# A change to a kernel

A Trainium2 kernel in raw Bass. Each change is traced through the code before it is run; then its result is given, and at the end why.

## The inputs

From the reference program:

~~~python
D_MODEL = 1024
BATCH = 1
SEQ = 1024
DEPTH = 2
DEC_BATCH = 8
DEC_SEQ = 1
PAST_LEN = 4096
PAGE_SIZE = 128
HEAD_DIM = 64
N_Q_HEADS = 8
N_KV_HEADS = 2
Q_PER_KV = N_Q_HEADS // N_KV_HEADS
ATTN_DIM = N_Q_HEADS * HEAD_DIM
KV_DIM = N_KV_HEADS * HEAD_DIM
CONV_GROUPS = 8
CONV_DIM = CONV_GROUPS * HEAD_DIM
MIX_DIM = ATTN_DIM + CONV_DIM
IN_DIM = ATTN_DIM + 2 * KV_DIM + 3 * CONV_DIM
WINDOW = 128
ATTN_BLOCK = 128
CONV_K = 3
ROPE_THETA = 10000.0
N_GROUPS = 4
EXPERTS_PER_GROUP = 8
N_EXPERTS = N_GROUPS * EXPERTS_PER_GROUP
TOP_K = 2
D_EXPERT = 512
MOE_BLOCK = 256
LN_EPS = 1e-5
DEEPNORM_ALPHA = (2 * DEPTH) ** 0.25
DEEPNORM_BETA = (8 * DEPTH) ** -0.25
kernel_name = 'hymba_swa_sinkconv_hmoe_step'
_drawn_inputs = setup_inputs
def setup_inputs(seed: int = 0) -> dict:
    key = jax.random.key(seed)
    ks = jax.random.split(key, 20)
    def nrm(k, shape, scale):
        return jax.random.normal(k, shape, jnp.float32) * scale
    buf = min(WINDOW, PAST_LEN)
    return {
        'x_prompt': nrm(ks[0], (BATCH, SEQ, D_MODEL), 1.0),
        'x_sample': nrm(ks[1], (DEC_BATCH, DEC_SEQ, D_MODEL), 1.0),
        'cache_k_win': nrm(ks[2], (DEPTH, DEC_BATCH, buf, N_KV_HEADS, HEAD_DIM), 1.0),
        'cache_v_win': nrm(ks[3], (DEPTH, DEC_BATCH, buf, N_KV_HEADS, HEAD_DIM), 1.0),
        'state_conv': nrm(ks[4], (DEPTH, DEC_BATCH, CONV_K - 1, CONV_DIM), 1.0),
        'w_in': nrm(ks[5], (DEPTH, D_MODEL, IN_DIM), D_MODEL ** -0.5),
        'w_o': nrm(ks[6], (DEPTH, MIX_DIM, D_MODEL), MIX_DIM ** -0.5 * DEEPNORM_BETA),
        'attn_sinks': nrm(ks[7], (DEPTH, N_Q_HEADS), 0.5),
        'conv_w': nrm(ks[8], (DEPTH, CONV_K, CONV_DIM), CONV_K ** -0.5),
        'ln1_g': 1.0 + nrm(ks[9], (DEPTH, D_MODEL), 0.02),
        'ln1_b': nrm(ks[10], (DEPTH, D_MODEL), 0.02),
        'w_router_group': nrm(ks[11], (DEPTH, D_MODEL, N_GROUPS), D_MODEL ** -0.5),
        'b_router_group': nrm(ks[12], (DEPTH, N_GROUPS), 0.01),
        'w_router_expert': nrm(ks[13], (DEPTH, D_MODEL, N_EXPERTS), D_MODEL ** -0.5),
        'b_router_expert': nrm(ks[14], (DEPTH, N_EXPERTS), 0.01),
        'w_gate': nrm(ks[15], (DEPTH, N_EXPERTS, D_MODEL, D_EXPERT), D_MODEL ** -0.5),
        'w_up': nrm(ks[16], (DEPTH, N_EXPERTS, D_MODEL, D_EXPERT), D_MODEL ** -0.5),
        'w_down': nrm(ks[17], (DEPTH, N_EXPERTS, D_EXPERT, D_MODEL), D_EXPERT ** -0.5 * DEEPNORM_BETA),
        'ln2_g': 1.0 + nrm(ks[18], (DEPTH, D_MODEL), 0.02),
        'ln2_b': nrm(ks[19], (DEPTH, D_MODEL), 0.02),
    }
def setup_inputs(seed=0):
    import zlib
    import numpy as np
    out = dict(_drawn_inputs(seed))
    spreads = {}
    factors = {'attn_sinks': 42.527, 'b_router_expert': 16.948, 'b_router_group': 8.0}
    for name, (base, spread) in spreads.items():
        noise = np.random.default_rng([zlib.crc32(name.encode()), seed]).standard_normal(out[name].shape)
        drawn = base * np.exp(spread * noise) if base else spread * noise
        out[name] = __import__('jax').numpy.asarray(drawn.astype(out[name].dtype))
    for name, factor in factors.items():
        out[name] = (out[name] * factor).astype(out[name].dtype)
    return out
~~~

## The kernel

This version passes the check below. Parts that the changes do not touch are left out, as marked.

~~~python
from contextlib import ExitStack, contextmanager
import numpy as np
import concourse.bass as bass
from concourse import mybir
F32 = mybir.dt.float32
I32 = mybir.dt.int32
ALU = mybir.AluOpType
ACT = mybir.ActivationFunctionType
AX = mybir.AxisListType
P = 128
DM = 1024
KD = DM // P
DEPTH = 2
SEQ = 1024
NS = 8
T = SEQ + NS
NB = SEQ // P
NT = NB + 1
# ... lines 19 to 21 left out
NE = NG * NE_G
# ... lines 23 to 30 left out
FIRST = 2
WIDE = 18
NPAIR = NE - WIDE
HALF = P // 2
# ... lines 35 to 42 stand in the diff
SKIP = 1 << 20
PAST = 4096
def settle(eng, passed):
    eng.sem_inc(passed, 1)
class Steps:
    def __init__(self, eng, sem, passed=None):
        self.eng, self.sem, self.base, self.n, self.passed = eng, sem, 0, 0, passed
    def mark(self, ins):
        ins.then_inc(self.sem, 1)
        self.n += 1
    def wait(self):
        self.eng.wait_ge(self.sem, self.base + self.n)
        if self.passed is not None:
            settle(self.eng, self.passed)
    def link(self, ins):
        self.mark(ins)
        self.wait()
    @contextmanager
    def loop(self, count, per):
        base, n = self.base, self.n
        if self.passed is not None:
            settle(self.eng, self.passed)
        with self.eng.Fori(0, count) as i:
            self.base, self.n = base + n + i * per, 0
            yield i
            assert self.n == per, self.n
        self.base, self.n = base, n + count * per
def build(nc, a):
    ctx = ExitStack()
    with ctx:
        def sb(name, shape, dt=F32):
            return ctx.enter_context(nc.sbuf_tensor(name, shape, dt))
        def sem(name):
            return ctx.enter_context(nc.semaphore(name))
        def ds(i, n):
            return bass.ds(i, n)
        ident = sb("ident", [P, P])
# ... lines 80 to 97 left out
        lnp = sb("lnp", [P, 4, DM])
        mhalf = sb("mhalf", [P, 1])
# ... lines 100 to 112 left out
        stat = sb("stat", [P, 12])
        mv = sb("mv", [P, 2, 2])
        rstd = sb("rstd", [P, 2, 2])
        sm = sb("sm", [P, 2, 5, QPK])
        rl = sb("rl", [P, NH])
        smp = sb("smp", [64, 8])
# ... lines 119 to 125 stand in the diff
            if len(shape) == 2:
                return v.rearrange("p (a b) -> p a b", a=shape[0])
            if len(shape) == 4:
                return v.rearrange("p (a b c d) -> p a b c d", a=shape[0], b=shape[1], c=shape[2])
            if len(shape) == 3:
                return v.rearrange("p (a b c) -> p a b c", a=shape[0], b=shape[1])
            return v
        xT = at(0, KD, T)
        zT = at(8256, 6, T)
        gT = at(14448, CG, T)
        wring = at(18576, 3, DM)
# ... lines 137 to 170 left out
        wd = (at(16448, FD, DM), at(20544, FD, DM))
        xg = at(24656, 2, DM)
        xg_by_row = [xg[:, n].rearrange("t (p k) -> t k p", k=KD) for n in range(2)]
        xgT = at(26704, 2, KD, P)
        sg = at(28752, FD * P)
# ... lines 176 to 190 stand in the diff
            "x1_out0", "x1_out1", "x1t_mm", "x1t_a", "x1t_d", "rt_mm", "lg_ev", "lnp_in", "smp_in",
            "smp_q", "smp_s", "smp_max", "smp_p", "smp_n", "smp_t", "smp_pt", "smp_o", "smp_sel", "smp_ot", "smp_mix",
# ... lines 193 to 223 stand in the diff
                eng.sem_inc(s[n], BASE)
        @block.sync
        def _(sp):
            raise_to_base(sp, "sync")
# ... lines 228 to 238 left out
            def x_tile(t, slot, rows):
                sp.dma_start(x2[0:rows, slot], a["x_all"][ds(t * P, rows), :]).then_inc(s[f"xin{slot}"], 16)
            sp.dma_start(ident[:], a["c_ident"]).then_inc(s["ident_in"], 16)
            x_tile(0, 0, P)
            x_tile(1, 1, P)
            settle(sp, s["sp_passed"])
            with sp.Fori(0, 3) as i:
                for slot in range(2):
                    sp.wait_ge(s["xt_mm"], BASE + 2 * i + slot + 3)
                    x_tile(2 * i + slot + 2, slot, P)
            sp.wait_ge(s["xt_mm"], BASE + 7 + 2)
            x_tile(8, 0, NS)
            def w_tile(c, slot):
                sp.wait_ge(s["proj_mm"], BASE + c * NCH)
                settle(sp, s["sp_passed"])
                sp.dma_start(wring[:, slot], a["w_in"][c]).then_inc(s[f"w_in{slot}"], 16)
            for slot in range(3):
                sp.dma_start(wring[:, slot], a["w_in"][slot]).then_inc(s[f"w_in{slot}"], 16)
            for dst, src in consts:
# ... lines 258 to 264 stand in the diff
                sp.dma_start(lnp[:].rearrange("p a d -> p (a d)"), a["ln"][l].partition_broadcast(P)
                             ).then_inc(s["lnp_in"], 16)
                sp.dma_start(kTs[:, :, 0:P], a["cache_kT"][l]).then_inc(s["smp_in"], 16)
                sp.dma_start(vS, a["cache_v"][l].rearrange("b s d -> s b d")).then_inc(s["smp_in"], 16)
                sp.dma_start(wo, a["w_o"][l].rearrange("(k p) n -> p k n", p=P)).then_inc(s["wo_in"], 16)
                settle(sp, s["sp_passed"])
                with sp.Fori(0, NTILE // 3 - 1) as i:
                    for slot in range(3):
                        w_tile(NTILE * l + 3 * i + slot + 3, slot)
                def res_in(b, slot, rows, after):
                    sp.wait_ge(s["ln_add"], BASE + after)
                    settle(sp, s["sp_passed"])
                    sp.dma_start(xres[0:rows, slot], a["y_all"][l, ds(b * P, rows), :]
                                 ).then_inc(s[f"xr_in{slot}"], 16)
                def x1_out(b, slot, rows):
                    sp.wait_ge(s["x1_ready"], BASE + NT * l + b + 1)
                    settle(sp, s["sp_passed"])
                    sp.dma_start(a["xs1"][ds(b * P, rows), :], x1[0:rows, slot]).then_inc(s[f"x1_out{slot}"], 16)
                sp.wait_ge(s["copied"], BASE + 16)
                sp.wait_ge(s["conv_done"], BASE + (l + 1) * CG)
                sp.wait_ge(s["stage_done"], BASE + NB * l + 1)
# ... lines 286 to 294 left out
                sp.wait_ge(s["stage_done"], BASE + NB * (l + 1))
                settle(sp, s["sp_passed"])
                sp.dma_start(a["o_kp"][l], zT[:, 0, SEQ - P:SEQ]).then_inc(s["small_out"], 16)
                sp.dma_start(a["o_vp"][l], zT[:, 5, SEQ - P:SEQ]).then_inc(s["small_out"], 16)
                sp.dma_start(a["o_ks"][l], kTs[:, :, 1:P + 1]).then_inc(s["small_out"], 16)
                sp.dma_start(a["o_vs"][l, :, 0:P - 1, :].rearrange("b s d -> s b d"), vS[1:P]
                             ).then_inc(s["small_out"], 16)
                sp.dma_start(a["o_vs"][l, :, P - 1, :], vnew).then_inc(s["small_out"], 16)
# ... lines 303 to 316 left out
                sp.wait_ge(s["small_out"], BASE + 16 * 7 * (l + 1))
                settle(sp, s["sp_passed"])
                sp.wait_ge(s["gate_staged"], BASE + NT * (l + 1))
# ... lines 320 to 328 left out
                settle(sp, s["sp_passed"])
                sp.wait_ge(s["x1_out1"], BASE + 16 * 4 * (l + 1))
                settle(sp, s["sp_passed"])
# ... lines 332 to 334 left out
                def ranked_in(n, slot, col):
                    e = sp.value_load(order[0:1, ds(col, 1)], min_val=0, max_val=NE - 1)
                    gate_up_in(n, slot, e)
                    down_in(n, slot, e)
                sp.wait_ge(s["idx_ready"], BASE + l + 1)
                settle(sp, s["sp_passed"])
                with sp.Fori(0, NPAIR) as i:
                    ranked_in(2 * i + 2, 0, i + FIRST)
# ... lines 343 to 348 stand in the diff
                    sp.wait_ge(s["dn_mm"], BASE + NE * (l + 1) + 2)
                    settle(sp, s["sp_passed"])
                    with sp.Fori(0, OVER) as o:
                        sp.wait_ge(s["ov_dn"], BASE + OVER * l + o)
                        settle(sp, s["sp_passed"])
                        e = sp.value_load(over[0:1, ds(o, 1)], min_val=0, max_val=NE - 1)
                        for dst, w in ((wg[0], "w_gate"), (wu[0], "w_up")):
                            sp.dma_start(dst, a[w][l, e].rearrange("(p k) f -> p k f", p=P)
                                         ).then_inc(s["ov_w"], 16)
                        sp.dma_start(wd[0], a["w_down"][l, e].rearrange("(k p) f -> p k f", p=P)
                                     ).then_inc(s["ov_w"], 16)
                with sp.Else():
# ... lines 361 to 400 stand in the diff
            raise_to_base(pe, "tensor")
            mm = nc.tensor.matmul
            tr = nc.tensor.transpose
            pe.sem_inc(s["xt_mm"], 2)
            pe.sem_inc(s["proj_mm"], 6)
            pe.sem_inc(s["wo_mm"], 2)
            pe.sem_inc(s["gu_mm"], 4)
# ... lines 408 to 433 stand in the diff
                        pe.wait_ge(s["act_ev"], BASE + (l * NTILE + c) * NCH + ch + 1)
                        for k in range(KD):
                            last = mm(ps[:, 3 * half + ch, 0:CH], wring[:, slot, k * P:(k + 1) * P],
                                      xT[:, k, ch * CH:(ch + 1) * CH], start=(k == 0), stop=(k == KD - 1))
                        last.then_inc(s["proj_mm"], 1)
                def rotate(r):
                    for ch in range(NCH):
                        i = NCH * r + ch
                        pe.wait_ge(s["act_ev"], BASE + (l * NTILE + r) * NCH + ch + 1 + 6)
                        pe.wait_ge(s["rot_used"], BASE + 15 * l + max(i - 1, 0))
                        mm(ps[:, 6 + i % 2, 0:CH], rotm[:], ztmp[:, r % 2, ch * CH:(ch + 1) * CH],
                           start=True, stop=True).then_inc(s["rot_mm"], 1)
                for c in range(6):
                    project(c, c % 3, c % 2, c // 3)
                    if c == 0:
                        pe.wait_ge(s["const_in"], BASE + 16 * N_CONST)
                        pe.wait_ge(s["init"], BASE + 6)
# ... lines 451 to 457 left out
                pe.wait_ge(s["lnp_in"], BASE + 16 * (l + 1))
                def values_transposed(b):
                    pe.wait_ge(s["stage_done"], BASE + NB * l + b + 1)
                    pe.wait_ge(s["o_norm"], BASE + NB * l + b)
                    tr(ps[:, 4, 0:P], vs, ident[:]).then_inc(s["v_t"], 1)
                    pe.wait_ge(s["pt_ev"], BASE + 2 * (NB * l + b))
# ... lines 464 to 678 left out
                with pe.If(pe.value_load(over[0:1, OVER:OVER + 1], min_val=0, max_val=OVER) > 0):
# ... lines 680 to 682 left out
                    with pe.Fori(0, OVER) as o:
                        n = OVER * l + o
                        pe.wait_ge(s["ov_xin"], BASE + n + 1)
# ... lines 686 to 688 left out
                        pe.wait_ge(s["ov_xa"], BASE + n + 1)
                        pe.wait_ge(s["ov_w"], BASE + 48 * (n + 1))
# ... lines 691 to 700 left out
                                          start=(f == 0), stop=(f == FD - 1))
                        last.then_inc(s["ov_dn"], 1)
                with pe.Else():
                    pe.sem_inc(s["ov_xt"], OVER)
# ... lines 705 to 716 stand in the diff
            act.sem_inc(s["xt_a"], 2)
            act.sem_inc(s["act_ev"], 6)
            def xt_evict(g, slot, col, rows):
                act.wait_ge(s["xt_mm"], BASE + g + 3)
                nc.scalar.copy(xT[:, 0:4, ds(col, rows)],
                               ps[:, 2 * slot, :].rearrange("p (k t) -> p k t", k=4)[:, :, 0:rows]
                               ).then_inc(s["xt_a"], 1)
            def xt_tiles(g0):
                with act.Fori(0, 4) as i:
                    for slot in range(2):
                        xt_evict(g0 + 2 * i + slot, slot, (2 * i + slot) * P, P)
                xt_evict(g0 + 8, 0, SEQ, NS)
            xt_tiles(0)
            with act.Fori(0, DEPTH) as l:
                def evict(c, half, dst):
                    for ch in range(NCH):
                        n = (l * NTILE + c) * NCH + ch
                        act.wait_ge(s["proj_mm"], BASE + n + 1 + 6)
                        nc.scalar.copy(dst[:, ch * CH:(ch + 1) * CH], ps[:, 3 * half + ch, 0:CH]
                                       ).then_inc(s["act_ev"], 1)
                for c in range(5):
                    act.wait_ge(s["rot_mm"], BASE + 15 * l + max(c - 1, 0) * NCH)
                    act.wait_ge(s["cos_done"], BASE + 15 * l + max(c - 1, 0) * NCH)
                    evict(c, c % 2, ztmp[:, c % 2])
                evict(5, 1, zT[:, 5])
                with act.Fori(0, CG // 2) as i:
                    for n in range(6):
                        if n % 3 == 0:
                            act.wait_ge(s["conv_done"], BASE + CG * l + 2 * i + n // 3)
                        evict(6 + 6 * i + n, n % 2, (cbuf, hbuf, bbuf)[n % 3])
                def softmax(b):
                    n = NB * l + b
                    for h in range(NKV):
# ... lines 750 to 753 left out
                        nc.scalar.activation(sm[:, h, 4], sm[:, h, 2], ACT.Exp).then_inc(s["p_ready"], 1)
# ... lines 755 to 762 left out
                def normed(b, rows):
                    m = NT * l + b
                    act.wait_ge(s["ln_rstd"], BASE + m + 1)
                    nc.scalar.activation(t1[0:rows], t1[0:rows], ACT.Identity, bias=rstd[0:rows, 0, 1:2],
                                         scale=rstd[0:rows, 0, 0:1]).then_inc(s["ln_hat"], 1)
# ... lines 768 to 811 left out
                def silu(e, rows):
                    n = NE * l + e
                    for q in range(2):
                        act.wait_ge(s["gu_mm"], BASE + 2 * n + q + 1 + 4)
                        act.wait_ge(s["h_ready"], BASE + 2 * n + q - 1)
                        src = ps[:, 2 + q, 0:256] if rows == P else ps[HALF:P, 2 + q, 0:256]
                        nc.scalar.activation(sg[0:rows, q * 256:(q + 1) * 256], src, ACT.Silu).then_inc(s["silu"], 1)
                def ht_evict(e, rows):
                    n = NE * l + e
                    act.wait_ge(s["ht_mm"], BASE + 2 * n + 1)
                    nc.scalar.copy(hT[:, 0:2, 0:rows], ps[:, 4, 0:256].rearrange("p (f t) -> p f t", f=2)[:, :, 0:rows]
                                   ).then_inc(s["ht_a"], 1)
                def y_evict(e, slot, rows):
                    n = NE * l + e
                    act.wait_ge(s["dn_mm"], BASE + n + 3)
                    act.wait_ge(s["ys_free"], BASE + n + 1)
                    nc.scalar.copy(ys[0:rows, slot, 0:512], ps[0:rows, 6, :]).then_inc(s["y_a"], 1)
# ... lines 829 to 840 left out
                with act.Fori(0, NPAIR) as i:
                    pair(2 * i + 2, HALF, True)
                pair(NE - 2, P, False)
                with act.If(act.value_load(over[0:1, OVER:OVER + 1], min_val=0, max_val=OVER) > 0):
                    with act.Fori(0, OVER) as o:
                        n = OVER * l + o
                        act.wait_ge(s["ov_xt"], BASE + n + 1)
                        nc.scalar.copy(xgT[:, 0].rearrange("p k t -> p (k t)"),
                                       ps[:, 0:2, :].rearrange("p a b -> p (a b)")).then_inc(s["ov_xa"], 1)
                        act.wait_ge(s["ov_gu"], BASE + n + 1)
                        nc.scalar.activation(sg, ps[:, 2, :], ACT.Silu
                                             ).then_inc(s["ov_silu"], 1)
# ... lines 853 to 873 stand in the diff
            v = nc.vector
            step = Steps(dve, s["dve_step"])
            dve.sem_inc(s["xt_d"], 2)
            v.memset(ones[:], 1.0).then_inc(s["init"], 1)
            v.memset(mhalf[:], -0.5).then_inc(s["init"], 1)
            v.memset(kwin[:], 0.0).then_inc(s["init"], 1)
            v.memset(vnat[:], 0.0).then_inc(s["init"], 1)
            v.memset(logits[:], 0.0).then_inc(s["init"], 1)
            v.memset(over_f[:], 0.0).then_inc(s["init"], 1)
            def xt_evict(g, slot, col, rows):
                dve.wait_ge(s["xt_mm"], BASE + g + 3)
                v.tensor_copy(xT[:, 4:8, ds(col, rows)],
                              ps[:, 2 * slot + 1, :].rearrange("p (k t) -> p k t", k=4)[:, :, 0:rows]
                              ).then_inc(s["xt_d"], 1)
# ... lines 888 to 892 left out
            dve.wait_ge(s["init"], BASE + 6)
            dve.wait_ge(s["const_in"], BASE + 16 * N_CONST)
            settle(dve, s["dve_passed"])
            def moments(t, slot, rows, done):
                for h in range(2):
                    step.mark(v.bn_stats(stat[0:rows, 6 * h:6 * h + 6], t[:, h * 512:(h + 1) * 512]))
                step.wait()
                settle(dve, s["dve_passed"])
                v.bn_aggr(mv[0:rows, slot], stat[0:rows]).then_inc(done, 1)
            with step.loop(DEPTH, STEPS_LAYER) as l:
                for r in range(5):
                    for ch in range(NCH):
                        i = NCH * r + ch
                        cols = slice(ch * CH, (ch + 1) * CH)
                        dve.wait_ge(s["rot_mm"], BASE + 15 * l + i + 1)
                        v.tensor_tensor(rot[:, i % 2], ps[:, 6 + i % 2, 0:CH], sinT[:, cols], ALU.mult
                                        ).then_inc(s["rot_used"], 1)
                        dve.wait_ge(s["rot_used"], BASE + 15 * l + i + 1)
# ... lines 911 to 932 left out
                    v.tensor_tensor(gTg[:, SEQ:T], accs, bbuf[:, SEQ:T], ALU.mult).then_inc(s["conv_done"], 1)
# ... lines 934 to 1146 left out
                for k in range(2):
# ... lines 1148 to 1153 left out
                    for q, w in ((2, gate), (1, kscale), (0, tokens1)):
                        ins = v.tensor_tensor(block_of[:, c, q * NBLK:(q + 1) * NBLK], in_block,
# ... lines 1156 to 1166 left out
                v.tensor_copy(sidx[:], row).then_inc(s["idx_ready"], 1)
# ... lines 1168 to 1173 left out
                def hidden(e, col, rows):
                    n = NE * l + e
                    for q in range(2):
# ... lines 1177 to 1180 left out
                        v.scalar_tensor_tensor(hid[0:rows, cols], up, inv[0:rows, 2, ds(col, 1)], sg[0:rows, cols],
                                               ALU.mult, ALU.mult).then_inc(s["h_ready"], 1)
                def ht_evict(e, rows):
                    n = NE * l + e
                    dve.wait_ge(s["ht_mm"], BASE + 2 * n + 2)
                    v.tensor_copy(hT[:, 2:4, 0:rows], ps[:, 5, 0:256].rearrange("p (f t) -> p f t", f=2)[:, :, 0:rows]
                                  ).then_inc(s["ht_d"], 1)
                def y_evict(e, slot, rows):
                    n = NE * l + e
                    dve.wait_ge(s["dn_mm"], BASE + n + 3)
                    dve.wait_ge(s["ys_free"], BASE + n + 1)
                    v.tensor_copy(ys[0:rows, slot, 512:DM], ps[P - rows:P, 7, :]).then_inc(s["y_d"], 1)
# ... lines 1193 to 1204 left out
                settle(dve, s["dve_passed"])
                with dve.Fori(0, NPAIR) as i:
                    pair(2 * i + 2, (i + FIRST, i + WIDE), HALF, True)
                pair(NE - 2, (WIDE - 2, WIDE - 1), P, False)
                settle(dve, s["dve_passed"])
                with dve.If(dve.value_load(over[0:1, OVER:OVER + 1], min_val=0, max_val=OVER) > 0):
                    settle(dve, s["dve_passed"])
                    with dve.Fori(0, OVER) as o:
                        n = OVER * l + o
                        dve.wait_ge(s["ov_silu"], BASE + n + 1)
                        v.tensor_tensor(hT.rearrange("p f t -> p (f t)"), ps[:, 4, :], sg, ALU.mult).then_inc(s["ov_h"], 1)
                        dve.wait_ge(s["ov_dn"], BASE + n + 1)
                        v.tensor_scalar(ys[:, 0], ps[:, 6:8, :].rearrange("p a b -> p (a b)"),
                                        inv[:, 2, ds(o + NE, 1)], None, ALU.mult).then_inc(s["ov_y"], 1)
# ... lines 1219 to 1253 stand in the diff
            g = nc.gpsimd
            step = Steps(pool, s["pool_step"], s["pool_passed"])
            pool.wait_ge(s["const_in"], BASE + 16 * N_CONST)
            pool.wait_ge(s["init"], BASE + 6)
            def inverse_std(rows, slot, done):
                r = slice(0, rows)
                step.link(g.tensor_scalar(rstd[r, slot, 1:2], mv[r, slot, 1:2], EPS, None, ALU.add))
                step.link(g.tensor_tensor(rstd[r, slot, 0:1], rstd[r, slot, 1:2], mhalf[r], ALU.pow))
                step.link(g.tensor_tensor(rstd[r, slot, 1:2], mv[r, slot, 0:1], rstd[r, slot, 0:1], ALU.mult))
                g.tensor_scalar(rstd[r, slot, 1:2], rstd[r, slot, 1:2], -1.0, None, ALU.mult).then_inc(done, 1)
            with step.loop(DEPTH, STEPS_POOL) as l:
                for r in range(5):
                    for ch in range(NCH):
                        cols = slice(ch * CH, (ch + 1) * CH)
                        pool.wait_ge(s["act_ev"], BASE + (l * NTILE + r) * NCH + ch + 1 + 6)
                        g.tensor_tensor(zT[:, r, cols], ztmp[:, r % 2, cols], cosT[:, cols], ALU.mult
                                        ).then_inc(s["cos_done"], 1)
                pool.wait_ge(s["state_in"], BASE + 16 * (l + 1))
                settle(pool, s["pool_passed"])
                g.tensor_copy(su[:, :, 0:2], st[:]).then_inc(s["state_set"], 1)
                pool.wait_ge(s["conv_done"], BASE + CG * (l + 1))
                pool.wait_ge(s["rope_done"], BASE + 15 * (l + 1))
                pool.wait_ge(s["act_ev"], BASE + (l + 1) * NTILE * NCH + 6)
                def stage(b, slot):
# ... lines 1278 to 1283 left out
                    pool.sem_inc(s["stage_done"], 1)
                def stage_gate(b, slot, cols):
# ... lines 1286 to 1288 left out
                    g.tensor_copy(mixT[:, slot, 4:8, 0:cols], gT[:, :, ds(b * P, cols)]).then_inc(s["gate_staged"], 1)
# ... lines 1290 to 1306 left out
                pool.sem_inc(s["smp_q"], 1)
# ... lines 1308 to 1318 left out
                def gather(e, slot, col, rows):
                    n = NE * l + e
                    pool.wait_ge(s["xg_mm"], BASE + n + 1)
                    settle(pool, s["pool_passed"])
                    step.link(g.tensor_copy(gcol[:, slot:slot + 1], gidx[:, ds(col, 1)]))
                    g.indirect_dma_start(out=xg[0:rows, slot], out_offset=None, in_=a["xs1"],
                                         in_offset=bass.IndirectOffsetOnAxis(ap=gcol[0:rows, slot:slot + 1], axis=0),
                                         bounds_check=T - 1, oob_is_err=False).then_inc(s[f"xg_in{slot}"], 16)
                def scatter(e, slot, turn, col, rows):
                    n = NE * l + e
                    if turn is not None:
                        pool.wait_ge(s[f"sc_out{slot}"], 16 * (NE // 2 * l + turn))
                        settle(pool, s["pool_passed"])
                    step.link(g.tensor_copy(scol[:, slot:slot + 1], sidx[:, ds(col, 1)]))
                    pool.sem_inc(s["ys_free"], 1)
                    pool.wait_ge(s["y_a"], BASE + n + 1)
                    pool.wait_ge(s["y_d"], BASE + n + 1)
                    settle(pool, s["pool_passed"])
                    g.indirect_dma_start(out=a["ytok"].rearrange("k t d -> (k t) d"),
# ... lines 1338 to 1340 left out
                pool.wait_ge(s["idx_ready"], BASE + l + 1)
                pool.wait_ge(s["x1_out0"], BASE + 16 * 5 * (l + 1))
                pool.wait_ge(s["x1_out1"], BASE + 16 * 4 * (l + 1))
                pool.wait_ge(s["smp_mix"], BASE + l + 1)
# ... lines 1345 to 1363 stand in the diff
                with pool.If(pool.value_load(over[0:1, OVER:OVER + 1], min_val=0, max_val=OVER) > 0):
                    pool.wait_ge(s["xg_mm"], BASE + NE * (l + 1) + 2)
                    for slot in range(2):
                        pool.wait_ge(s[f"sc_out{slot}"], 16 * (NE // 2) * (l + 1))
                    settle(pool, s["pool_passed"])
                    before = pool.value_load(over[0:1, OVER + 1:OVER + 2], min_val=0, max_val=DEPTH - 1)
                    with pool.Fori(0, OVER) as o:
# ... lines 1371 to 1373 left out
                        settle(pool, s["pool_passed"])
                        g.tensor_copy(gcol[:, 0:1], gidx[:, ds(o + NE, 1)]).then_inc(s["ov_col"], 1)
                        g.tensor_copy(scol[:, 0:1], sidx[:, ds(o + NE, 1)]).then_inc(s["ov_col"], 1)
                        pool.wait_ge(s["ov_col"], BASE + 2 * (n + 1))
                        settle(pool, s["pool_passed"])
                        g.indirect_dma_start(out=xg[:, 0], out_offset=None, in_=a["xs1"],
# ... lines 1380 to 1382 left out
                        pool.sem_inc(s["ov_xin"], 1)
                        pool.wait_ge(s["ov_y"], BASE + n + 1)
                        settle(pool, s["pool_passed"])
                        g.indirect_dma_start(out=a["ytok"].rearrange("k t d -> (k t) d"),
                                             out_offset=bass.IndirectOffsetOnAxis(ap=scol[:, 0:1], axis=0),
                                             in_=ys[:, 0], in_offset=None,
                                             bounds_check=2 * T - 1, oob_is_err=False).then_inc(s["ov_sc"], 16)
                        pool.wait_ge(s["ov_sc"], sent)
                        pool.sem_inc(s["ov_out"], 1)
                with pool.Else():
# ... lines 1393 to 1417 stand in the diff
    from concourse.bass_utils import run_bass_kernel_spmd as _run
    f = {n: _np.asarray(v) for n, v in inputs.items()}
    L = DEPTH
    f32 = _np.float32
# ... lines 1422 to 1430 left out
    pos = _np.concatenate([_np.arange(SEQ), _np.full(NS, PAST)]).astype(f32)
# ... lines 1432 to 1476 left out
    for name, v in arrays.items():
        feed[f"in_{name}"] = v = _np.ascontiguousarray(v)
        aps[name] = nc.dram_tensor(f"in_{name}", v.shape, mybir.dt.from_np(v.dtype), kind="ExternalInput").ap()
    for name, shape in outs.items():
        aps[name] = nc.dram_tensor(f"out_{name}", shape, F32, kind="ExternalOutput").ap()
    aps["xs1"] = nc.dram_tensor("xs1", (T, DM), F32).ap()
    aps["ytok"] = nc.dram_tensor("ytok", (2, T, DM), F32).ap()
# ... lines 1484 to 1496 left out
~~~

## The check

Each version is built for the chip and then run in the instruction-level simulator with its race detector on. The run must end, and the outputs must be finite and agree with the reference within bounds. A version can fail by a data race, a semaphore race, a deadlock, NaN or inf, wrong values, a read of memory that it has not written, or a refusal by the build. The simulator fills memory that was never written with NaN and refuses most reads of bytes that still belong to an earlier tile.

## Change 1, to the kernel above

~~~diff
--- before.py
+++ after.py
@@ -35,8 +35,8 @@
 NBLK = NE + OVER
 ALPHA = (2 * DEPTH) ** 0.25
 EPS = 1e-5
-STEPS_LAYER = 292
-STEPS_POOL = 147
+STEPS_LAYER = 301
+STEPS_POOL = 129
 BIG = 1e30
 BASE = 2
 BY_POOL = ("xg_in0", "xg_in1", "sc_out0", "sc_out1", "ov_x", "ov_sc")
@@ -119,7 +119,7 @@
         su = sb("su", [P, CG * NS, 3])
         st = sb("st", [P, CG * NS, 2])
         upo = sb("upo", [P, CG, 2])
-        arena = sb("arena", [P, 39800])
+        arena = sb("arena", [P, 40544])
         def at(off, *shape, parts=P):
             n = int(np.prod(shape))
             v = arena[0:parts, off:off + n]
@@ -176,15 +176,16 @@
         hid = at(29264, FD * P)
         hT = at(29776, FD, P)
         ys = at(30288, 2, DM)
-        l2in = at(8256, 2, 3 * DM)
-        t2 = at(21648, NT, DM)
+        x1r = [at(32336 + 1024 * t, DM) for t in range(NB)] + [at(27496, DM, parts=NS)]
+        y_at = [8256 + 1024 * i for i in range(10)] + [21648 + 1024 * i for i in range(5)] + [28528 + 1024 * i for i in range(3)]
+        y0 = [at(y_at[2 * t], DM) for t in range(NT)]
+        y1 = [at(y_at[2 * t + 1], DM) for t in range(NT)]
         x2 = at(16448, 2, DM)
-        def t2_of(t, rows):
-            return t2[0:rows, ds(t, 1), :].rearrange("p a d -> p (a d)")
+        LN2_ORDER = [NB] + list(range(NB))
         ps = ctx.enter_context(nc.psum_tensor("ps", [P, 8, 512], F32))
         s = {n: sem(n) for n in (
-            "const_in", "init", "copied", "ident_in", "xin0", "xin1", "xt_mm", "xt_a", "xt_d", "x2_ready", "x2_out0",
-            "x2_out1", "w_in0", "w_in1", "w_in2", "proj_mm", "act_ev", "rot_mm", "rot_used",
+            "const_in", "init", "copied", "ident_in", "xin0", "xin1", "xt_mm", "xt_a", "xt_d", "x2_ready", "x2_out", "l2_x", "l2_pair", "l2_stat", "l2_rstd",
+            *(f"l2_in{t}" for t in range(NT)), "w_in0", "w_in1", "w_in2", "proj_mm", "act_ev", "rot_mm", "rot_used",
             "cos_done", "rope_done", "conv_done", "state_in", "state_set", "stage_done", "gate_staged", "v_t", "v_ev",
             "s_mm", "sm_ready", "p_ready", "pt_mm", "pt_ev", "pv_mm", "o_norm", "ot_mm", "ot_ev", "wo_in",
             "wo_mm", "xr_in0", "xr_in1", "ln_stat", "ln_rstd", "ln_hat", "ln_scaled", "ln_add", "x1_ready",
@@ -193,31 +194,31 @@
             "small_out", "rk_m", "rk_c", "rk_r", "rk_inv", "idx_ready",
             "wg_in0", "wg_in1", "wu_in0", "wu_in1", "wd_in0", "wd_in1", "xg_in0", "xg_in1", "xg_mm",
             "xg_a", "xg_d", "gu_mm", "silu", "h_ready", "dn_mm", "y_a", "y_d", "sc_out0", "sc_out1", "ht_mm", "ht_a", "ht_d",
-            "l2_in0", "l2_in1", "l2_add", "l2_stat", "l2_rstd", "l2_hat", "l2_scaled", "dve_step", "pool_step",
+            "dve_step", "pool_step",
             "pe_passed", "dve_passed", "pool_passed", "sp_passed", "rk_exp", "rk_soft",
             "ys_free", "ov_xin", "ov_out", "ov_w", "ov_x", "ov_col", "ov_xt", "ov_xa", "ov_gu", "ov_silu", "ov_h", "ov_dn", "ov_y", "ov_sc")}
         N_CONST = 19
         block = ctx.enter_context(nc.Block())
         SIGNALS = {
             "sync": (
-                "const_in", "copied", "ident_in", "l2_in0", "l2_in1", "lnp_in", "ov_w", "small_out", "smp_in", "state_in", "w_in0",
+                "const_in", "copied", "ident_in", *(f"l2_in{t}" for t in range(NT)), "l2_x", "lnp_in", "ov_w", "small_out", "smp_in", "state_in", "w_in0",
                 "w_in1", "w_in2", "wd_in0", "wd_in1", "wg_in0", "wg_in1", "wo_in", "wu_in0", "wu_in1", "x1_out0",
-                "x1_out1", "x2_out0", "x2_out1", "xin0", "xin1", "xr_in0", "xr_in1"),
+                "x1_out1", "x2_out", "xin0", "xin1", "xr_in0", "xr_in1"),
             "tensor": (
                 "dn_mm", "gu_mm", "ht_mm", "ot_mm", "ov_dn", "ov_gu", "ov_xt", "proj_mm", "pt_mm", "pv_mm", "rk_c", "rk_inv",
                 "rot_mm", "rt_mm", "s_mm", "smp_o", "smp_ot", "smp_s", "smp_t", "v_t", "wo_mm", "x1t_mm", "xg_mm",
                 "xt_mm"),
             "scalar": (
-                "act_ev", "ht_a", "l2_hat", "ln_hat", "ot_ev", "ov_silu", "ov_xa", "p_ready", "pt_ev", "rk_exp", "silu",
+                "act_ev", "ht_a", "ln_hat", "ot_ev", "ov_silu", "ov_xa", "p_ready", "pt_ev", "rk_exp", "silu",
                 "smp_n", "x1t_a", "xg_a", "xt_a", "y_a"),
             "vector": (
-                "conv_done", "h_ready", "ht_d", "idx_ready", "init", "l2_add", "l2_scaled", "l2_stat", "lg_ev", "ln_add",
+                "conv_done", "h_ready", "ht_d", "idx_ready", "init", "l2_stat", "x2_ready", "lg_ev", "ln_add",
                 "ln_scaled", "ln_stat", "o_norm", "ov_h", "ov_y", "rk_m", "rk_r", "rk_soft", "rope_done",
                 "rot_used", "sm_ready", "smp_max", "smp_mix", "smp_p", "smp_pt", "smp_sel", "v_ev", "x1_ready", "x1t_d", "xg_d",
                 "xt_d", "y_d"),
             "gpsimd": (
-                "cos_done", "gate_staged", "l2_rstd", "ln_rstd", "ov_col", "ov_out", "ov_xin", "smp_q",
-                "stage_done", "state_set", "x2_ready", "ys_free"),
+                "cos_done", "gate_staged", "l2_pair", "l2_rstd", "ln_rstd", "ov_col", "ov_out", "ov_xin", "smp_q",
+                "stage_done", "state_set", "ys_free"),
         }
         def raise_to_base(eng, name):
             for n in SIGNALS[name]:
@@ -258,7 +259,7 @@
                 sp.dma_start(dst if isinstance(dst, bass.AP) else dst[:], src).then_inc(s["const_in"], 16)
             sp.dma_start(a["y_all"][0], a["x_all"]).then_inc(s["copied"], 16)
             with sp.Fori(0, DEPTH) as l:
-                sp.wait_ge(s["x2_ready"], BASE + 9 * l)
+                sp.wait_ge(s["xt_mm"], BASE + NT * (l + 1) + 2)
                 sp.wait_ge(s["x1_ready"], BASE + 9 * l)
                 settle(sp, s["sp_passed"])
                 sp.dma_start(st[:], a["state"][l]).then_inc(s["state_in"], 16)
@@ -343,6 +344,8 @@
                     ranked_in(2 * i + 3, 1, i + WIDE)
                 for slot in range(2):
                     ranked_in(NE - 2 + slot, slot, WIDE - 2 + slot)
+                for t in range(NB):
+                    sp.dma_start(x1r[t], a["xs1"][t * P:(t + 1) * P, :]).then_inc(s["l2_x"], 16)
                 sp.wait_ge(s["idx_ready"], BASE + l + 1)
                 settle(sp, s["sp_passed"])
                 with sp.If(sp.value_load(over[0:1, OVER:OVER + 1], min_val=0, max_val=OVER) > 0):
@@ -361,40 +364,26 @@
                     sp.sem_inc(s["ov_w"], 48 * OVER)
                 sp.wait_ge(s["ov_out"], BASE + OVER * (l + 1))
                 settle(sp, s["sp_passed"])
-                def l2(t, slot, rows, after):
-                    sp.wait_ge(s["l2_add"], BASE + after)
-                    settle(sp, s["sp_passed"])
-                    for n, src in enumerate((a["ytok"][0], a["ytok"][1], a["xs1"])):
-                        sp.dma_start(l2in[0:rows, slot, n * DM:(n + 1) * DM], src[ds(t * P, rows), :]
-                                     ).then_inc(s[f"l2_in{slot}"], 16)
-                def x2_out(t, slot, rows):
-                    sp.wait_ge(s["x2_ready"], BASE + NT * l + t + 1)
-                    settle(sp, s["sp_passed"])
-                    sp.dma_start(a["y_all"][l + 1, ds(t * P, rows), :], x2[0:rows, slot]
-                                 ).then_inc(s[f"x2_out{slot}"], 16)
                 sp.wait_ge(s["sc_out0"], 16 * (NE // 2) * (l + 1))
                 sp.wait_ge(s["sc_out1"], 16 * (NE // 2) * (l + 1))
-                l2(0, 0, P, NT * l)
-                l2(1, 1, P, NT * l)
-                l2(2, 0, P, NT * l + 1)
-                settle(sp, s["sp_passed"])
-                with sp.Fori(0, 2) as i:
-                    for slot in range(2):
-                        l2(2 * i + slot + 3, 1 - slot, P, NT * l + 2 * i + slot + 2)
-                        x2_out(2 * i + slot, slot, P)
-                l2(7, 1, P, NT * l + 6)
-                x2_out(4, 0, P)
-                l2(8, 0, NS, NT * l + 7)
-                x2_out(5, 1, P)
-                x2_out(6, 0, P)
-                x2_out(7, 1, P)
+                settle(sp, s["sp_passed"])
+                for t in LN2_ORDER:
+                    rows = P if t < NB else NS
+                    r = slice(t * P, t * P + rows)
+                    if t == NB:
+                        sp.dma_start(x1r[t], a["xs1"][r, :]).then_inc(s[f"l2_in{t}"], 16)
+                    sp.dma_start(y0[t][0:rows], a["ytok"][0, r, :]).then_inc(s[f"l2_in{t}"], 16)
+                    sp.dma_start(y1[t][0:rows], a["ytok"][1, r, :]).then_inc(s[f"l2_in{t}"], 16)
                 with sp.If(l < DEPTH - 1):
                     for slot in range(3):
                         w_tile((l + 1) % DEPTH * NTILE + slot, slot)
-                x2_out(8, 0, NS)
-                sp.wait_ge(s["x2_out0"], BASE + 16 * 5 * (l + 1))
-                settle(sp, s["sp_passed"])
-                sp.wait_ge(s["x2_out1"], BASE + 16 * 4 * (l + 1))
+                for p, t in enumerate(LN2_ORDER):
+                    rows = P if t < NB else NS
+                    sp.wait_ge(s["x2_ready"], BASE + NT * l + p + 1)
+                    settle(sp, s["sp_passed"])
+                    sp.dma_start(a["y_all"][l + 1, t * P:t * P + rows, :], x1r[t][0:rows]
+                                 ).then_inc(s["x2_out"], 16)
+                sp.wait_ge(s["x2_out"], BASE + 16 * NT * (l + 1))
                 settle(sp, s["sp_passed"])
         @block.tensor
         def _(pe):
@@ -408,26 +397,28 @@
             pe.sem_inc(s["dn_mm"], 2)
             pe.sem_inc(s["xg_mm"], 2)
             pe.wait_ge(s["ident_in"], BASE + 16)
-            def x_transposed(g, slot, rows):
-                pe.wait_ge(s["xt_a"], BASE + g + 1)
-                pe.wait_ge(s["xt_d"], BASE + g + 1)
+            def x_transposed(src, slot, rows):
                 if rows < P:
                     settle(pe, s["pe_passed"])
                 for k in range(KD):
                     last = tr(ps[:, 2 * slot + k // 4, (k % 4) * P:(k % 4) * P + rows],
-                              x2[0:rows, slot, k * P:(k + 1) * P], ident[0:rows, 0:rows])
+                              src[0:rows, k * P:(k + 1) * P], ident[0:rows, 0:rows])
                 last.then_inc(s["xt_mm"], 1)
+            def first_x_transposed(g, slot, rows):
+                pe.wait_ge(s["xt_a"], BASE + g + 1)
+                pe.wait_ge(s["xt_d"], BASE + g + 1)
+                x_transposed(x2[:, slot], slot, rows)
             settle(pe, s["pe_passed"])
             with pe.Fori(0, 4) as i:
                 for slot in range(2):
                     pe.wait_ge(s[f"xin{slot}"], BASE + 16 * (i + 1))
-                    x_transposed(2 * i + slot, slot, P)
+                    first_x_transposed(2 * i + slot, slot, P)
             pe.wait_ge(s["xin0"], BASE + 16 * 5)
-            x_transposed(8, 0, NS)
+            first_x_transposed(8, 0, NS)
+            pe.wait_ge(s["xt_d"], BASE + NT + 2)
             settle(pe, s["pe_passed"])
             with pe.Fori(0, DEPTH) as l:
                 pe.wait_ge(s["xt_a"], BASE + NT * (l + 1) + 2)
-                pe.wait_ge(s["xt_d"], BASE + NT * (l + 1) + 2)
                 def project(c, slot, half, turn):
                     pe.wait_ge(s[f"w_in{slot}"], BASE + 16 * (6 * l + turn + 1))
                     for ch in range(NCH):
@@ -705,12 +696,10 @@
                     pe.sem_inc(s["ov_gu"], OVER)
                     pe.sem_inc(s["ov_dn"], OVER)
                 settle(pe, s["pe_passed"])
-                with pe.Fori(0, 4) as i:
-                    for slot in range(2):
-                        pe.wait_ge(s["x2_ready"], BASE + NT * l + 2 * i + slot + 1)
-                        x_transposed(NT * (l + 1) + 2 * i + slot, slot, P)
-                pe.wait_ge(s["x2_ready"], BASE + NT * l + 9)
-                x_transposed(NT * (l + 1) + 8, 0, NS)
+                for p, t in enumerate(LN2_ORDER):
+                    pe.wait_ge(s["x2_ready"], BASE + NT * l + p + 1)
+                    pe.wait_ge(s["xt_a"], BASE + NT * (l + 1) + p + 1)
+                    x_transposed(x1r[t], p % 2, P if t < NB else NS)
         @block.scalar
         def _(act):
             raise_to_base(act, "scalar")
@@ -853,21 +842,12 @@
                 with act.Else():
                     act.sem_inc(s["ov_xa"], OVER)
                     act.sem_inc(s["ov_silu"], OVER)
-                def normed2(t, slot, rows):
-                    act.wait_ge(s["l2_rstd"], BASE + NT * l + t + 1)
-                    nc.scalar.activation(t2_of(t, rows), t2_of(t, rows), ACT.Identity,
-                                         bias=rstd[0:rows, slot, 1:2], scale=rstd[0:rows, slot, 0:1]
-                                         ).then_inc(s["l2_hat"], 1)
-                normed2(0, 0, P)
-                normed2(1, 1, P)
-                with act.Fori(0, 3) as i:
-                    for slot in range(2):
-                        normed2(2 * i + slot + 2, slot, P)
-                        xt_evict(NT * (l + 1) + 2 * i + slot, slot, (2 * i + slot) * P, P)
-                normed2(8, 0, NS)
-                xt_evict(NT * (l + 1) + 6, 0, 6 * P, P)
-                xt_evict(NT * (l + 1) + 7, 1, 7 * P, P)
-                xt_evict(NT * (l + 1) + 8, 0, SEQ, NS)
+                for p, t in enumerate(LN2_ORDER):
+                    rows = P if t < NB else NS
+                    act.wait_ge(s["xt_mm"], BASE + NT * (l + 1) + p + 3)
+                    nc.scalar.copy(xT[:, :, t * P:t * P + rows],
+                                   ps[:, 2 * (p % 2):2 * (p % 2) + 2, :].rearrange("p a (k t) -> p (a k) t", k=4)[:, :, 0:rows]
+                                   ).then_inc(s["xt_a"], 1)
         @block.vector
         def _(dve):
             raise_to_base(dve, "vector")
@@ -1219,35 +1199,24 @@
                 with dve.Else():
                     dve.sem_inc(s["ov_h"], OVER)
                     dve.sem_inc(s["ov_y"], OVER)
-                def add2(t, slot, rows, turn):
-                    m = NT * l + t
-                    dve.wait_ge(s[f"l2_in{slot}"], BASE + 48 * ((5 - slot) * l + turn + 1))
-                    tv = t2_of(t, rows)
-                    step.link(v.scalar_tensor_tensor(tv, l2in[0:rows, slot, 2 * DM:], ALPHA, l2in[0:rows, slot, 0:DM],
-                                                     ALU.mult, ALU.add))
-                    v.tensor_tensor(tv, tv, l2in[0:rows, slot, DM:2 * DM], ALU.add).then_inc(s["l2_add"], 1)
-                    dve.wait_ge(s["l2_add"], BASE + m + 1)
+                def layer_norm2(t, rows, p):
+                    r = slice(0, rows)
+                    dve.wait_ge(s["l2_pair"], BASE + NT * l + p + 1)
+                    step.link(v.scalar_tensor_tensor(y0[t][r], x1r[t][r], ALPHA, y0[t][r], ALU.mult, ALU.add))
+                    for h in range(2):
+                        step.mark(v.bn_stats(stat[r, 6 * h:6 * h + 6], y0[t][r, h * 512:(h + 1) * 512]))
+                    step.wait()
                     settle(dve, s["dve_passed"])
-                    moments(tv, slot, rows, s["l2_stat"])
-                def scaled2(t, slot, rows):
-                    dve.wait_ge(s["l2_hat"], BASE + NT * l + t + 1)
-                    v.tensor_tensor(t2_of(t, rows), t2_of(t, rows), lnp[0:rows, 2], ALU.mult
-                                    ).then_inc(s["l2_scaled"], 1)
-                add2(0, 0, P, 0)
-                add2(1, 1, P, 0)
-                scaled2(0, 0, P)
-                settle(dve, s["dve_passed"])
-                with step.loop(3, 6) as i:
-                    for slot in range(2):
-                        add2(2 * i + slot + 2, slot, P, i + 1)
-                        scaled2(2 * i + slot + 1, 1 - slot, P)
-                        xt_evict(NT * (l + 1) + 2 * i + slot, slot, (2 * i + slot) * P, P)
-                add2(8, 0, NS, 4)
-                scaled2(7, 1, P)
-                xt_evict(NT * (l + 1) + 6, 0, 6 * P, P)
-                scaled2(8, 0, NS)
-                xt_evict(NT * (l + 1) + 7, 1, 7 * P, P)
-                xt_evict(NT * (l + 1) + 8, 0, SEQ, NS)
+                    v.bn_aggr(mv[r, p % 2], stat[r]).then_inc(s["l2_stat"], 1)
+                    dve.wait_ge(s["l2_stat"], BASE + NT * l + p + 1)
+                    step.link(v.scalar_tensor_tensor(y0[t][r], y0[t][r], mv[r, p % 2, 0:1], lnp[r, 2],
+                                                     ALU.subtract, ALU.mult))
+                    dve.wait_ge(s["l2_rstd"], BASE + NT * l + p + 1)
+                    v.scalar_tensor_tensor(x1r[t][r], y0[t][r], rstd[r, p % 2, 0:1], lnp[r, 3], ALU.mult, ALU.add
+                                           ).then_inc(s["x2_ready"], 1)
+                dve.wait_ge(s["l2_x"], BASE + 16 * NB * (l + 1))
+                for p, t in enumerate(LN2_ORDER):
+                    layer_norm2(t, P if t < NB else NS, p)
         @block.gpsimd
         def _(pool):
             raise_to_base(pool, "gpsimd")
@@ -1345,19 +1314,19 @@
                 pool.wait_ge(s["wo_mm"], BASE + NT * (l + 1) + 2)
                 gather(0, 0, 0, P)
                 gather(1, 1, 1, P)
+                gather(2, 0, FIRST, P)
                 scatter(0, 0, None, 0, P)
-                gather(2, 0, FIRST, P)
+                gather(3, 1, WIDE, HALF)
                 scatter(1, 1, None, 1, P)
-                gather(3, 1, WIDE, HALF)
                 with step.loop(NPAIR - 1, 4) as i:
+                    gather(2 * i + 4, 0, i + FIRST + 1, P)
                     scatter(2 * i + 2, 0, i + 1, i + FIRST, P)
-                    gather(2 * i + 4, 0, i + FIRST + 1, P)
+                    gather(2 * i + 5, 1, i + WIDE + 1, HALF)
                     scatter(2 * i + 3, 1, i + 1, i + WIDE, HALF)
-                    gather(2 * i + 5, 1, i + WIDE + 1, HALF)
+                gather(NE - 2, 0, WIDE - 2, P)
                 scatter(NE - 4, 0, NE // 2 - 2, WIDE - 3, P)
-                gather(NE - 2, 0, WIDE - 2, P)
+                gather(NE - 1, 1, WIDE - 1, P)
                 scatter(NE - 3, 1, NE // 2 - 2, NE - 1, HALF)
-                gather(NE - 1, 1, WIDE - 1, P)
                 for slot in range(2):
                     scatter(NE - 2 + slot, slot, NE // 2 - 1, WIDE - 2 + slot, P)
                 settle(pool, s["pool_passed"])
@@ -1393,25 +1362,21 @@
                     pool.sem_inc(s["ov_col"], 2 * OVER)
                     pool.sem_inc(s["ov_xin"], OVER)
                     pool.sem_inc(s["ov_out"], OVER)
-                def inverse2(t, slot, rows):
-                    pool.wait_ge(s["l2_stat"], BASE + NT * l + t + 1)
+                def pair_sum(t, rows):
+                    pool.wait_ge(s[f"l2_in{t}"], BASE + (32 if t < NB else 48) * (l + 1))
                     settle(pool, s["pool_passed"])
-                    inverse_std(rows, slot, s["l2_rstd"])
-                def finish2(t, slot, rows, turn):
-                    pool.wait_ge(s["l2_scaled"], BASE + NT * l + t + 1)
-                    pool.wait_ge(s["xt_mm"], BASE + NT * (l + 1) + t + 1)
-                    pool.wait_ge(s[f"x2_out{slot}"], BASE + 16 * ((5 - slot) * l + turn))
-                    g.tensor_tensor(x2[0:rows, slot], t2_of(t, rows), lnp[0:rows, 3], ALU.add).then_inc(s["x2_ready"], 1)
-                inverse2(0, 0, P)
-                with step.loop(3, 6) as i:
-                    for slot in range(2):
-                        inverse2(2 * i + slot + 1, 1 - slot, P)
-                        finish2(2 * i + slot, slot, P, i)
-                inverse2(7, 1, P)
-                finish2(6, 0, P, 3)
-                inverse2(8, 0, NS)
-                finish2(7, 1, P, 3)
-                finish2(8, 0, NS, 4)
+                    g.tensor_tensor(y0[t][0:rows], y0[t][0:rows], y1[t][0:rows], ALU.add).then_inc(s["l2_pair"], 1)
+                def inverse2(p, rows):
+                    r = slice(0, rows)
+                    pool.wait_ge(s["l2_stat"], BASE + NT * l + p + 1)
+                    settle(pool, s["pool_passed"])
+                    step.link(g.tensor_scalar(rstd[r, p % 2, 1:2], mv[r, p % 2, 1:2], EPS, None, ALU.add))
+                    g.tensor_tensor(rstd[r, p % 2, 0:1], rstd[r, p % 2, 1:2], mhalf[r], ALU.pow).then_inc(s["l2_rstd"], 1)
+                pair_sum(NB, NS)
+                for p in range(NT):
+                    if p < NB:
+                        pair_sum(p, P)
+                    inverse2(p, P if p else NS)
 def kernel(**inputs):
     import numpy as _np
     import concourse.bacc as _bacc
~~~

### Trace

**Step 1. Hunks in order.**
- `STEPS_LAYER` 292→301, `STEPS_POOL` 147→129.
- Arena 39800→40544 floats per partition.
- `l2in` and `t2` go; `x1r`, `y0`, `y1`, `LN2_ORDER` arrive.
- Semaphores `x2_out`, `l2_x`, `l2_pair`, `l2_in0..8` arrive; `l2_add`, `l2_hat`, `l2_scaled`, `x2_out0/1` go; `x2_ready` moves to "vector".
- SP: layer-top wait becomes `xt_mm`; early loads of `x1r`; new LN2 loads and stores.
- PE: transposes read `x1r`, banks 0-3, without `xt_d` per layer.
- ACT: evicts both banks into `xT`. DVE: `layer_norm2`.
- Pool: each gather moved before a scatter; `pair_sum` and a shorter `inverse2`.

**Step 2. Step counts.** Old DVE per tile: one link plus two `bn_stats` marks, 3×9=27. New: two links plus two marks, 4×9=36. 292+9=301. Old Pool: three links ×9=27; new one ×9=9; 147−18=129. The gather/scatter loop still makes 4 links, as `step.loop(NPAIR - 1, 4)` says. `assert self.n == per` holds.

**Step 3. Addresses.** `x1r[7]` spans 39504..40528, inside 40544. `x1r[8]` is 27496..28520 on 8 partitions. `y_at` covers 8256..18496, 21648..26768 and 28528..31600: 18 tiles, none overlapping another, nor `x1r`, nor `xT` (0..8256), nor `wring` (18576..21648). Growth is 2976 bytes; the whole sum cannot be formed because allocations are left out.

**Step 4. Are the y tiles loaded over live MoE data?** Of the MoE buffers whose offsets are printed, they cover `wd`, `xg`, `xgT`'s tail, `sg`, `hid`, `hT`, `ys`. SP first waits `ov_out` and both `sc_out` at their full counts. A finished scatter implies both halves of `ys` were evicted, hence `dn_mm`, hence the `hT` and `wd` reads. Every overflow result ends in `ov_sc` before `ov_out`. Nothing there is still in use.

**Step 5. The early `x1r` loads.** They are issued after the last `ranked_in`, before scatters end. The destination 32336..40528 starts exactly where `ys` ends (30288+2048). The source `xs1` was completed under the `x1_out` waits (`x1_out1` is printed on SP; Pool waits for both). What other arena views lie above 32336 is left out (lines 137 to 170). Attention buffers there would be dead, as the last `ranked_in` follows earlier experts. A constant or routing table there would be destroyed; no printed line shows one, and `lnp`, `mhalf`, `stat`, `mv`, `rstd` are separate tensors.

**Step 6. Load counts.** `l2_x`: 8 DMAs, 128 per layer, awaited as `BASE + 16 * NB * (l + 1)`. `l2_in{t}`: 32 for t<8, 48 for t=8, awaited the same way. Each wait needs the total of everything issued, so partial increments cannot satisfy it. `x1r[8]` reaches DVE through `l2_in8` → Pool → `l2_pair`. `x2_out`: 9×16, matched by the final wait.

**Step 7. Order of tiles.** Pool sums tile 8, then p=0 sums tile 0, so `l2_pair` position p is `LN2_ORDER[p]`. `inverse2(0, NS)` comes from `P if p else NS`. p=8: no sum, `inverse2(8, P)` for tile 7. Pool always supplies pair p+1 before waiting for `l2_stat` p+1, so no cycle forms.

**Step 8. DVE arithmetic and hazards.** y0 becomes α·x1+pair, linked; two `bn_stats` are awaited; `bn_aggr` is awaited through `l2_stat`; (y0−mean)·g is linked; after `l2_rstd`, y0·rstd+b. That is the layer norm. All operands start at partition 0 in SBUF, so no two inputs lie in different quadrants. `stat` is rewritten only after `l2_stat`. `mv[p%2]` is rewritten at p+2, after `l2_rstd` p showed Pool had read it. Can Pool's `pow` at p+2 overwrite `rstd[...,0:1]` before DVE's final op of p reads it? Pool waits for `bn_aggr` p+2, two tiles later on DVE. The Trainium skill's ScalarE/VectorE pages state strict FIFO with the pipe drained between operations, and DVE's own step waits intervene; that read is over.

**Step 9. PSUM.** Before layer end, `xt_a` = BASE+9(l+1)+2. p=0 needs +1, p=1 needs +2, p=2 needs +3, which ACT gives after evicting p=0 from banks 0,1. At p=8, +9 requires p=6's eviction. ACT waits `xt_mm` at +p+3, starting from +2. Only ACT reads those banks now, and next-layer `project` waits `xt_a` +11 in total. Earlier DVE reads of banks 2,3 precede `x2_ready` in DVE order. The merged view has outer step 512=4×128, so "(a k)" is one regular stride. For tile 8 the outputs are [128,8], and only 8 columns are read. For layer 0 the single `xt_d` wait, BASE+NT+2, equals 2 raised plus 9 evictions.

**Step 10. Pool reordering.** `gather(2)` waits `xg_mm` BASE+3, expert 0's transpose, which needs only gather 0. `gather(3)` needs expert 1's transpose, after scatter 0 raised `ys_free`. Middle trip: `gather(2i+4)` needs transpose 2i+2; scatter 2i+1 already released its `ys`. `gather(2i+5)` needs 2i+3, after scatter 2i+2. Last: `gather(NE-1)` needs transpose NE-3, after scatter NE-4. Each transpose precedes its own down projection, so the unreleased `ys` is not in its dependency. The exact PE and ACT pair order is left out, but an inversion there would need a transpose behind its own expert's output. `gcol` is rewritten only after `xg_mm`, so the prior gather finished.

**Step 11. Next layer.** New `w_tile` loads precede `x2_out`, so projections 0 to 2 can be evicted while stores still read `x1r`. Could `ztmp` overlap `x1r`? Its offset is left out. Sizes 2064 (`ztmp`), 688 (`rot`) and 3×1032 (conv buffers) from 21648 sum to 27496, exactly `x1r[8]`'s start, which suggests `ztmp` sits below. Over the y tiles, ACT writes only after full `xt_a`, which follows every `x2_ready`. Tiles from c=3 need weights SP issues after the `x2_out` wait. `lnp` is reloaded after `xt_mm` at the layer top, hence after DVE's reads; `wo` and `vS` also follow `x2_out`.

**Step 12. DRAM reuse.** `ytok` reads finish before Pool passes `l2_in`, so next scatters are ordered. `xs1` reads finish before `x2_ready`. `y_all[l+1]` is read only after the `x2_out` wait.

**Step 13. Weighing.** No printed line yields a fault. The riskiest new access is the `x1r` store still reading while the next layer begins; `sp.wait_ge(s["x2_out"], BASE + 16 * NT * (l + 1))` closes it for SP-fed work, and layout arithmetic suggests the rest. The unseen arena above 32336 is the remaining doubt. The forecast is a pass.

Verdict before the run: it passes the check (chance of passing: 80 in 100).

### Result

The version passed the check.

## Why change 1 passed

A near version failed with a data race:

~~~text
RaceCondition: Single-core race (core 0)
WRITE(arena) without proper synchronization with prior op READ(arena) which is PE instruction #2924, but this WRITE is only synchronized with PE instructions through #2873. The current op is SDMA packets on HWDGE queue of SP (qSPDynamicHW) engines 0,1,2,3,4,5,6,7,8,9,10,11,12,13,14,15 (#215 on engine 0).
Prior Instruction I-3017 :  PE Matmult out=[dt.float32@ps_set+256:[[4096, 128], [1, 128]]] in=[dt.float32@ident_set:[[128, 128], [1, 128]], dt.float32@arena_set+37712:[[40544, 128], [1, 128]]] start_tensor_calc=True stop_tensor_calc=True is_transpose=True tile_size=(128, 128) tile_position=(0, 0) 
[cut]
~~~

From that version to this one:

~~~diff
--- before.py
+++ after.py
@@ -260,5 +260,5 @@
             sp.dma_start(a["y_all"][0], a["x_all"]).then_inc(s["copied"], 16)
             with sp.Fori(0, DEPTH) as l:
-                sp.wait_ge(s["x2_ready"], BASE + 9 * l)
+                sp.wait_ge(s["xt_mm"], BASE + NT * (l + 1) + 2)
                 sp.wait_ge(s["x1_ready"], BASE + 9 * l)
                 settle(sp, s["sp_passed"])
@@ -1207,4 +1207,5 @@
                         step.mark(v.bn_stats(stat[r, 6 * h:6 * h + 6], y0[t][r, h * 512:(h + 1) * 512]))
                     step.wait()
+                    settle(dve, s["dve_passed"])
                     v.bn_aggr(mv[r, p % 2], stat[r]).then_inc(s["l2_stat"], 1)
                     dve.wait_ge(s["l2_stat"], BASE + NT * l + p + 1)
~~~

The easiest place to break is the reuse of `x1r` at the turn of a layer. The new PE transposes, `x_transposed(x1r[t], p % 2, ...)`, read the arena after DVE has raised `x2_ready`. The stores raise `x2_out` from that same point, so neither semaphore tells SP that PE has finished.

The near version's layer-top wait was `sp.wait_ge(s["x2_ready"], BASE + 9 * l)`. Its message names a PE transpose reading `arena_set+37712`. That is 32336 + 5·1024 + 256: `x1r[5]`, k = 2, at position 6, and the output `ps_set+256` agrees. The unordered write is an SP DMA into the arena. It is likely the next layer's `kTs` load, whose offset is left out.

This version waits for `xt_mm` at `BASE + NT * (l + 1) + 2`: the 2 raised at the start, 9 first transposes, and 9 for each finished layer. The increment sits on each tile's last transpose, and the Trainium skill's TensorE page says matmuls complete in program order. So every read of `x1r` is over before SP loads. The ordering rule applied comes from the message and the semaphore code. The added `settle(dve, s["dve_passed"])` does not touch this pair.

The old kernel transposed `x2`, which Pool wrote after the scaled tile was ready.

The trace in hindsight. The forecast was right, but the real risk was only half closed. Step 11 cites `xt_mm` for `lnp` alone and says "`wo` and `vS` also follow `x2_out`". That is true but insufficient: `x2_out` orders the stores, not PE's reads, and the near run raced with it in place. Step 13 then ranks the store as the riskiest access instead of the transposes. Step 4's "`xgT`'s tail" is incomplete: the y tiles also cover its head, 26704..26768. Step 1 lists `l2_in0..8` as arriving, but `l2_in0` and `l2_in1` were already there and only `l2_in2..8` are new. Step 8 credits strict FIFO and a drained pipe to the ScalarE and VectorE pages. The Trainium skill states the FIFO rule on its PSUM and TensorE pages, and its VectorE page says that an operation which is not held starts earlier; Pool's wait for `l2_stat`, raised by DVE's later `bn_aggr`, carries that argument. The other counts recompute correctly.

Steps 5, 10 and 11 rested on left-out lines: the arena above 32336, the pair order on PE and ACT, and the `ztmp` offset. The pass settles these for the simulator's check; the chip was not run.

To carry over. When a change makes another engine read a buffer that later DMAs overwrite, check that the DMA issuer waits on that reader's own completion count or on a signal that itself waited for it, not only on the producer's semaphore or on the buffer's store.
